# Rescheduling of the recurrent scan's chunk-pair loop: output product, group-norm sums, gate product and convolution sums moved between PSUM banks and engine slots

A Trainium2 kernel in raw Bass, reviewed for correctness before it was run.

## The reference

~~~python
import jax, jax.numpy as jnp
from jax import lax
import numpy as np
D_MODEL = 1024
BATCH = 1
SEQ = 512
DEPTH = 1
CHUNK = 64
MIX_WIDTH = D_MODEL
HEAD_DIM = 64
CONV_WIDTH = MIX_WIDTH // 2
RWKV_WIDTH = MIX_WIDTH - CONV_WIDTH
CONV_GROUPS = CONV_WIDTH // HEAD_DIM
RWKV_HEADS = RWKV_WIDTH // HEAD_DIM
CONV_K = 3
DECAY_LORA = 64
AAA_LORA = 64
GATE_LORA = 128
N_EXPERTS = 32
TOP_K = 4
D_FF = D_MODEL
SWIGLU_LIMIT = 7.0
SWIGLU_ALPHA = 1.702
MOE_BLOCK = 128
NORM_EPS = 1e-5
GN_EPS = HEAD_DIM * 1e-5
CONV_COLS = 3 * CONV_WIDTH
RWKV_COLS = 3 * RWKV_WIDTH + DECAY_LORA + AAA_LORA + GATE_LORA
IN_COLS = CONV_COLS + RWKV_COLS
kernel_name = "hymba_conv_rwkv7_moe_encoder"
def rms_norm(x, g):
    xf = x.astype(jnp.float32)
    y = xf * lax.rsqrt(jnp.mean(xf * xf, axis=-1, keepdims=True) + NORM_EPS)
    return (y * g.astype(jnp.float32)).astype(x.dtype)
def group_rms_norm(y, g, groups):
    lead = y.shape[:-1]
    yf = y.astype(jnp.float32).reshape(*lead, groups, -1)
    yf = yf * lax.rsqrt(jnp.mean(yf * yf, axis=-1, keepdims=True) + NORM_EPS)
    return (yf.reshape(*lead, -1) * g.astype(jnp.float32)).astype(y.dtype)
def token_shift_lerp(p, mu):
    prev = jnp.pad(p, ((0, 0), (1, 0), (0, 0)))[:, :-1]
    return p + (prev - p) * mu
def causal_depthwise_conv(z, w):
    C = z.shape[-1]
    return lax.conv_general_dilated(
        z, w.reshape(CONV_K, 1, C).astype(z.dtype), window_strides=(1,),
        padding=[(CONV_K - 1, 0)], dimension_numbers=("NWC", "WIO", "NWC"),
        feature_group_count=C)
def short_conv_mixer(p, conv_w, conv_norm_g):
    u, b_gate, c_gate = jnp.split(p, 3, axis=-1)
    y = b_gate * causal_depthwise_conv(c_gate * u, conv_w)
    return group_rms_norm(y, conv_norm_g, CONV_GROUPS)
def wkv7_scan(r, w, k, v, kk, a):
    B_, S_, H, N = r.shape
    n_chunks = S_ // CHUNK
    def to_chunks(t):
        return t.reshape(B_, n_chunks, CHUNK, H, N).transpose(1, 2, 0, 3, 4)
    def frame_step(state, inp):
        r_t, w_t, k_t, v_t, kk_t, a_t = inp
        sa = jnp.einsum("bhvk,bhk->bhv", state, -kk_t)
        state = (state * w_t[:, :, None, :]
                 + sa[..., None] * (kk_t * a_t)[:, :, None, :]
                 + v_t[..., None] * k_t[:, :, None, :])
        return state, jnp.einsum("bhvk,bhk->bhv", state, r_t)
    def chunk_step(state, chunk_inp):
        return lax.scan(frame_step, state, chunk_inp)
    state0 = jnp.zeros((B_, H, N, N), jnp.float32)
    _, out = lax.scan(chunk_step, state0, tuple(to_chunks(t) for t in (r, w, k, v, kk, a)))
    return out.transpose(2, 0, 1, 3, 4).reshape(B_, S_, H, N)
def rwkv7_mixer(p, mu, w0, w_up, a0, a_up, g_up, k_k, k_a, r_k, gn_w, gn_b):
    B_, S_, _ = p.shape
    f32 = jnp.float32
    q = token_shift_lerp(p, mu)
    i1 = RWKV_WIDTH
    i2 = 2 * RWKV_WIDTH
    i3 = 3 * RWKV_WIDTH
    i4 = i3 + DECAY_LORA
    i5 = i4 + AAA_LORA
    r, k, v, dw, da, dg = jnp.split(q, [i1, i2, i3, i4, i5], axis=-1)
    w_log = -jax.nn.softplus(-(w0 + jnp.tanh(dw) @ w_up).astype(f32)) - 0.5
    decay = jnp.exp(-jnp.exp(w_log))
    a = jax.nn.sigmoid((a0 + da @ a_up).astype(f32))
    g = jax.nn.sigmoid(dg) @ g_up
    def heads(t):
        return t.astype(f32).reshape(B_, S_, RWKV_HEADS, HEAD_DIM)
    kk = heads(k * k_k)
    kk = kk / jnp.maximum(jnp.linalg.norm(kk, axis=-1, keepdims=True), 1e-12)
    k_mod = k.astype(f32) * (1.0 + (a - 1.0) * k_a.astype(f32))
    r_h, k_h, v_h = heads(r), heads(k_mod), heads(v)
    a_h, w_h = heads(a), heads(decay)
    o = wkv7_scan(r_h, w_h, k_h, v_h, kk, a_h)
    mean = jnp.mean(o, axis=-1, keepdims=True)
    var = jnp.mean(jnp.square(o - mean), axis=-1, keepdims=True)
    o = ((o - mean) * lax.rsqrt(var + GN_EPS)).reshape(B_, S_, RWKV_WIDTH)
    o = o * gn_w.astype(f32) + gn_b.astype(f32)
    bonus = jnp.sum(r_h * k_h * r_k.astype(f32), axis=-1, keepdims=True) * v_h
    o = o + bonus.reshape(B_, S_, RWKV_WIDTH)
    return (o * g.astype(f32)).astype(p.dtype)
def moe_ffn(h, w_router, b_router, w_gu, b_gu, w_down, b_down):
    B_, S_, D = h.shape
    n_tok = B_ * S_
    t = h.reshape(n_tok, D)
    logits = (t @ w_router + b_router).astype(jnp.float32)
    top_logit, top_e = lax.top_k(logits, TOP_K)
    gates = jax.nn.softmax(top_logit, axis=-1)
    n_assign = n_tok * TOP_K
    flat_e = top_e.reshape(n_assign).astype(jnp.int32)
    flat_tok = jnp.arange(n_assign, dtype=jnp.int32) // TOP_K
    order = jnp.argsort(flat_e)
    sorted_e = flat_e[order]
    counts = jnp.bincount(flat_e, length=N_EXPERTS).astype(jnp.int32)
    padded = (counts + MOE_BLOCK - 1) // MOE_BLOCK * MOE_BLOCK
    pad_end = jnp.cumsum(padded)
    pad_start = pad_end - padded
    start = jnp.cumsum(counts) - counts
    rank = jnp.arange(n_assign, dtype=jnp.int32) - start[sorted_e]
    dest = jnp.zeros((n_assign,), jnp.int32).at[order].set(pad_start[sorted_e] + rank)
    n_slots = n_assign + N_EXPERTS * MOE_BLOCK
    n_blocks = n_slots // MOE_BLOCK
    slot_tok = jnp.full((n_slots,), n_tok, jnp.int32).at[dest].set(flat_tok)
    block_e = jnp.minimum(
        jnp.searchsorted(pad_end, jnp.arange(n_blocks, dtype=jnp.int32) * MOE_BLOCK, side="right"),
        N_EXPERTS - 1).astype(jnp.int32)
    t_pad = jnp.concatenate([t, jnp.zeros((1, D), t.dtype)], axis=0)
    xin = t_pad[slot_tok].reshape(n_blocks, MOE_BLOCK, D)
    def expert_block(args):
        xb, e = args
        gu = xb @ w_gu[e] + b_gu[e]
        gate, up = gu[:, :D_FF], gu[:, D_FF:]
        gate = jnp.minimum(gate, SWIGLU_LIMIT)
        up = jnp.clip(up, -SWIGLU_LIMIT, SWIGLU_LIMIT)
        act = (up + 1.0) * (gate * jax.nn.sigmoid(SWIGLU_ALPHA * gate))
        return act @ w_down[e] + b_down[e]
    y_slots = lax.map(expert_block, (xin, block_e)).reshape(n_slots, D)
    y = y_slots[dest].reshape(n_tok, TOP_K, D)
    out = jnp.einsum("tkd,tk->td", y, gates.astype(y.dtype))
    return out.reshape(B_, S_, D)
def setup_inputs(seed: int = 0) -> dict:
    key = jax.random.key(seed)
    ks = jax.random.split(key, 26)
    f32 = jnp.float32
    L = DEPTH
    def nrm(k, shape, scale):
        return jax.random.normal(k, shape, f32) * scale
    def gain(k, shape):
        return 1.0 + 0.02 * jax.random.normal(k, shape, f32)
    return {
        "x": nrm(ks[0], (BATCH, SEQ, D_MODEL), 1.0),
        "w_in": nrm(ks[1], (L, D_MODEL, IN_COLS), D_MODEL ** -0.5),
        "conv_w": nrm(ks[2], (L, CONV_K, CONV_WIDTH), CONV_K ** -0.5),
        "conv_norm_g": gain(ks[3], (L, CONV_WIDTH)),
        "rwkv_mu": jax.random.uniform(ks[4], (L, RWKV_COLS), f32, 0.0, 1.0),
        "w0": jax.random.uniform(ks[5], (L, RWKV_WIDTH), f32, -6.0, 0.0),
        "w_up": nrm(ks[6], (L, DECAY_LORA, RWKV_WIDTH), 0.5 * DECAY_LORA ** -0.5),
        "a0": nrm(ks[7], (L, RWKV_WIDTH), 0.5),
        "a_up": nrm(ks[8], (L, AAA_LORA, RWKV_WIDTH), 0.5 * AAA_LORA ** -0.5),
        "g_up": nrm(ks[9], (L, GATE_LORA, RWKV_WIDTH), GATE_LORA ** -0.5),
        "k_k": 0.85 + 0.05 * jax.random.normal(ks[10], (L, RWKV_WIDTH), f32),
        "k_a": 1.0 + 0.05 * jax.random.normal(ks[11], (L, RWKV_WIDTH), f32),
        "r_k": nrm(ks[12], (L, RWKV_HEADS, HEAD_DIM), 0.1),
        "gn_w": gain(ks[13], (L, RWKV_WIDTH)),
        "gn_b": nrm(ks[14], (L, RWKV_WIDTH), 0.01),
        "w_out": nrm(ks[15], (L, MIX_WIDTH, D_MODEL), MIX_WIDTH ** -0.5),
        "norm_mix_g": gain(ks[16], (L, D_MODEL)),
        "norm_ffn_g": gain(ks[17], (L, D_MODEL)),
        "w_router": nrm(ks[18], (L, D_MODEL, N_EXPERTS), D_MODEL ** -0.5),
        "b_router": nrm(ks[19], (L, N_EXPERTS), 0.01),
        "w_gu": nrm(ks[20], (L, N_EXPERTS, D_MODEL, 2 * D_FF), D_MODEL ** -0.5),
        "b_gu": nrm(ks[21], (L, N_EXPERTS, 2 * D_FF), 0.01),
        "w_down": nrm(ks[22], (L, N_EXPERTS, D_FF, D_MODEL), D_FF ** -0.5),
        "b_down": nrm(ks[23], (L, N_EXPERTS, D_MODEL), 0.01),
        "norm_final_g": gain(ks[24], (D_MODEL,)),
    }
def reference(x, w_in, conv_w, conv_norm_g, rwkv_mu, w0, w_up, a0, a_up, g_up, k_k, k_a, r_k,
              gn_w, gn_b, w_out, norm_mix_g, norm_ffn_g, w_router, b_router, w_gu, b_gu,
              w_down, b_down, norm_final_g):
    for l in range(DEPTH):
        h = rms_norm(x, norm_mix_g[l])
        p = h @ w_in[l]
        y_conv = short_conv_mixer(p[..., :CONV_COLS], conv_w[l], conv_norm_g[l])
        y_rwkv = rwkv7_mixer(p[..., CONV_COLS:], rwkv_mu[l], w0[l], w_up[l], a0[l], a_up[l],
                             g_up[l], k_k[l], k_a[l], r_k[l], gn_w[l], gn_b[l])
        y = jnp.concatenate([y_conv, y_rwkv], axis=-1)
        x = x + y @ w_out[l]
        h = rms_norm(x, norm_ffn_g[l])
        x = x + moe_ffn(h, w_router[l], b_router[l], w_gu[l], b_gu[l], w_down[l], b_down[l])
    return rms_norm(x, norm_final_g)
_drawn_inputs = setup_inputs
def setup_inputs(seed=0):
    import zlib
    import numpy as np
    out = dict(_drawn_inputs(seed))
    spreads = {}
    factors = {'gn_b': 3.642, 'b_gu': 8.0, 'b_down': 8.0, 'norm_final_g': 2.855}
    for name, (base, spread) in spreads.items():
        noise = np.random.default_rng([zlib.crc32(name.encode()), seed]).standard_normal(out[name].shape)
        drawn = base * np.exp(spread * noise) if base else spread * noise
        out[name] = __import__('jax').numpy.asarray(drawn.astype(out[name].dtype))
    for name, factor in factors.items():
        out[name] = (out[name] * factor).astype(out[name].dtype)
    return out
~~~

## The kernel before

This version passed the check below.

Parts that the change does not touch are left out, as marked.

~~~python
import concourse.bass as bass
from concourse import mybir
from contextlib import ExitStack
F32 = mybir.dt.float32
BF16 = mybir.dt.bfloat16
I32 = mybir.dt.int32
ALU = mybir.AluOpType
ACT = mybir.ActivationFunctionType
AX = mybir.AxisListType
P = 128
D = 1024
KD = D // P
T = 512
NT = T // P
NJ = 4
C = 64
NCH = T // C
NCP = NCH // 2
NH = 8
E = 32
TOPK = 4
FF = 1024
SLOTS = P
HALF = SLOTS // 2
EXTRA = 16
NBLK = E + EXTRA
NQ = 26
GQ = 2
NG = NQ // GQ
Q_R, Q_K, Q_V, Q_WA, Q_G, Q_U, Q_B, Q_C = 0, 4, 8, 12, 13, 14, 18, 22
PC_GMIX, PC_GFFN, PC_CW, PC_CG, PC_MU = 0, 8, 16, 28, 32
PC_W0, PC_A0, PC_KK, PC_KA, PC_RK, PC_GNW, PC_GNB, PC_N = 46, 50, 54, 58, 62, 66, 70, 74
(M_ID, M_HEAD, M_STRICT, M_INCL, M_TRI, M_ONE, M_L1UP, M_LEV) = 0, 1, 2, 3, 4, 5, 6, 7
LEVELS = (2, 4, 8, 16, 32)
M_N = M_LEV + len(LEVELS)
EPS = 1e-5
GN_EPS = 64 * 1e-5
DECAY_SCALE = -0.6065306597126334
FAR = 1.0e6
def build(nc, x, w_in, pcol, consts, iota, wa_up, g_up, w_out, w_router, b_router,
          w_gu, b_gu, w_down, b_down, g_final, out):
    h2_dram = nc.dram_tensor("h2_scratch", (T, D), F32, kind="Internal").ap()
    y_dram = nc.dram_tensor("y_scratch", (T * TOPK, D), F32, kind="Internal").ap()
    ctx = ExitStack()
    with ctx:
        def sb(name, shape, dt=F32):
            return ctx.enter_context(nc.sbuf_tensor(name, shape, dt))
        def sem(name):
            return ctx.enter_context(nc.semaphore(name))
# ... lines 50 to 56 left out
        psum = ctx.enter_context(nc.psum_tensor("psum", [P, 8 * 512], F32))
# ... lines 58 to 84 left out
        LL, QB, MT, QK, TI, UI, XI, LB = (mat(n) for n in range(8))
# ... lines 86 to 110 left out
        NS = NT * E
# ... lines 112 to 179 left out
        pool_turns = sem("pool_turns")
        s_gu = [sem(f"gate_up_done{h}") for h in range(2)]
        s_act = [sem(f"act_ready{h}") for h in range(2)]
        fills = {}
        per_bank = [0] * 8
        def plan(name, b):
            per_bank[b] += 1
            fills[name] = (b, per_bank[b])
        LORA_AT, NORM_AT = 8, 10
        NLEV = len(LEVELS)
        for k in range(KD):
            plan(("hT", k), k)
        def between(cp, lev):
            work = []
            if cp > 0 and lev == 0:
                work.append((("var", cp - 1), 5))
            if cp > 0 and lev == 1:
                work.append((("g", cp - 1), 4))
            if cp in (1, 2) and lev in (2, 3):
                work.append((("conv", 2 * (cp - 1) + lev - 2), 5))
            return work
        def after_x2(a):
            return {2: (0,), 3: (1, 2, 3)}.get(a, ())
        for g in range(NG):
            for at_g, kinds in ((LORA_AT, ("w", "a")), (NORM_AT, ("kk", "bonus"))):
                for kind in kinds if g == at_g else ():
                    for j in range(NJ):
                        plan((kind, j), 4 + j)
            for q in range(g * GQ, (g + 1) * GQ):
                plan(("p", q), q % 4)
        for cp in range(NCP):
            for n in range(4):
                plan(("tm", cp, n), n)
            for name, b in (("L1", 4), ("LT", 6), ("MT", 0), ("QB", 2), ("QK", 4)):
                for par in range(2):
                    plan((name, cp, par), b + par)
            if cp > 0:
                plan(("mean", cp - 1), 4)
            for lev in range(NLEV):
                for par in range(2):
                    plan(("X", cp, lev, par), 6 + par)
                for par in range(2):
                    plan(("U", cp, lev, par), 2 + par)
                for name, b in between(cp, lev):
                    plan(name, b)
            plan(("mv", cp), 4)
            plan(("u0", cp), 5)
            plan(("wt", cp), 6)
            for c in (2 * cp, 2 * cp + 1):
                plan(("sa", c), 7)
                if c < NCH - 1:
                    plan(("st", c), c % 2)
            plan(("o", cp), 4)
        last_cp = NCP - 1
        X2_BANK = {0: 6, 1: 0, 2: 2, 3: 6}
        H2_BANK = {0: 4, 1: 0, 2: 4, 3: 2}
        for name, b in ((("mean", last_cp), 4), (("x2", 0, 0), 6), (("var", last_cp), 5), (("x2", 0, 1), 7),
                        (("g", last_cp), 4)):
            plan(name, b)
        for a in range(NT):
            if a > 0:
                for n in range(2):
                    plan(("x2", a, n), X2_BANK[a] + n)
            if a > 1:
                for m in after_x2(a):
# ... lines 245 to 247 left out
        for b, name in ((6, "lg"), (7, "rank"), (0, "cnt")):
            plan((name,), b)
        def fill(name):
            b, n = fills[name]
            if n > 1:
                nc.tensor.wait_ge(free[b], n - 1)
            return b
        def filled(eng, name):
            b, n = fills[name]
            eng.wait_ge(full[b], n)
            return b
        def slot(h):
            return (h % 2) * 4 + h // 2
        def flat(t):
# ... lines 262 to 331 left out
        def _(pool):
# ... lines 333 to 337 left out
            pool.drain().then_inc(init_done, 1)
            def conv(j):
                u, bg, z = pT[:, Q_U + j, :], pT[:, Q_B + j, :], pT[:, Q_C + j, :]
                pool.drain()
# ... lines 342 to 352 left out
                pool.drain()
                pool.tensor_tensor(z, u, u, ALU.mult).then_inc(conv_y, 1)
            def conv_norm(j):
                pool.wait_ge(conv_inv, j + 1)
                u, z = pT[:, Q_U + j, :], pT[:, Q_C + j, :]
                pool.drain()
# ... lines 359 to 365 left out
            for cp in range(NCP):
# ... lines 367 to 370 left out
                        filled(pool, ("X", cp, lev - 1, 1))
                    m = mats[:, M_LEV + lev:M_LEV + lev + 1, :].to_broadcast((P, NH, P))
                    pool.tensor_tensor(LB, LL, m, ALU.mult).then_inc(lb_ready, 1)
                    if lev < 2 and 2 * cp + lev < NCH - 1:
                        c = 2 * cp + lev
                        if c >= 2:
                            pool.wait_ge(st_ready, c - 1)
                        pool.tensor_tensor(pcm[c % 2], head_ones.rearrange("p (o v) -> p o v", o=1).to_broadcast((P, NJ, P)),
                                           pend[:, :, c:c + 1].to_broadcast((P, NJ, P)), ALU.mult).then_inc(pcm_ready, 1)
                if cp < 2:
                    for j in (2 * cp, 2 * cp + 1):
                        conv(j)
                if cp in (1, 2):
                    for j in (2 * cp - 2, 2 * cp - 1):
                        conv_norm(j)
            pool.wait_ge(ld_bias, 96)
            for n in range(3):
                rows = slice(n * E, (n + 1) * E)
                pool.drain()
                pool.tensor_copy(bparts[rows, :], bstage[rows, :])
            for rnd in range(1, 3):
                for n in range(rnd, 3):
                    rows = slice(n * E, (n + 1) * E)
                    pool.drain()
                    pool.tensor_tensor(bstage[rows, :], bstage[rows, :], bparts[rows, :], ALU.subtract)
                    pool.drain()
# ... lines 397 to 400 left out
            def gather(halves):
                src = h2_dram.rearrange("t (f n) -> (t f) n", f=2) if halves else h2_dram
                pool.indirect_dma_start(xg[:, 0:D // 2] if halves else xg, None, src,
                                        bass.IndirectOffsetOnAxis(ap=rown[:, 0:1], axis=0),
                                        bounds_check=src.shape[0] - 1, oob_is_err=False).then_inc(s_gath, 16)
            def scatter(halves):
                dst = y_dram.rearrange("t (f n) -> (t f) n", f=2) if halves else y_dram
                pool.indirect_dma_start(dst, bass.IndirectOffsetOnAxis(ap=rowc[:, 0:1], axis=0),
                                        yb[:, 0:D // 2] if halves else yb, None,
                                        bounds_check=dst.shape[0] - 1, oob_is_err=False).then_inc(s_scat, 16)
            def pool_block(i):
                pool.wait_ge(s_row, i + 3)
# ... lines 413 to 449 left out
        def _(act):
# ... lines 451 to 454 left out
            for a in range(NT):
# ... lines 456 to 458 left out
                nc.scalar.activation(rs[:, a:a + 1], ssq[:, a:a + 1], ACT.Sqrt, scale=1.0 / D,
                                     bias=eps_c).then_inc(root_done, 1)
            act.wait_ge(ld_par, 96)
            for k in range(1, KD, 2):
                b = filled(act, ("hT", k))
                nc.scalar.activation(hT[:, k, :], bank(b), ACT.Copy, scale=col(PC_GMIX + k)).then_inc(free[b], 1)
            def evacuate_p(q):
                b = filled(act, ("p", q))
                nc.scalar.activation(pT[:, q, :], bank(b), ACT.Copy).then_inc(free[b], 1)
                act.drain().then_inc(p_ready, 1)
            act.wait_ge(root_done, NT)
# ... lines 470 to 472 left out
            nc.scalar.activation(pT[0:64, Q_WA, :], pT[0:64, Q_WA, :], ACT.Tanh)
            nc.scalar.activation(pT[:, Q_G, :], pT[:, Q_G, :], ACT.Sigmoid).then_inc(lora_in, 1)
            for q in range(Q_G + 2, GQ * LORA_AT):
                evacuate_p(q)
            for kind, dst, bias_at, done in (("w", ldec, PC_W0, sig_ready), ("a", bt, PC_A0, a_ready)):
                for j in range(NJ):
                    b = filled(act, (kind, j))
                    nc.scalar.activation(dst[:, j, :], bank(b), ACT.Sigmoid, bias=col(bias_at + j)).then_inc(free[b], 1)
                act.drain().then_inc(done, 1)
            act.wait_ge(kr_ready, 1)
# ... lines 483 to 488 left out
            for j in range(NJ):
                b = filled(act, ("kk", j))
                nc.scalar.activation(dbuf[:, j, :], bank(b), ACT.Sqrt).then_inc(free[b], 1)
            act.drain().then_inc(kkroot_ready, 1)
            act.wait_ge(kmod_ready, 1)
            nc.scalar.activation(e2, cdec, ACT.Exp, scale=-1.0)
            for q in range(GQ * NORM_AT, NQ):
                evacuate_p(q)
                if q == NQ - 3:
                    act.wait_ge(e1_free, 1)
                    nc.scalar.activation(dbuf, cdec, ACT.Exp).then_inc(e_ready, 1)
            def cols3(t, cp):
                return t[:, :, cp * P:(cp + 1) * P]
            def bank3(b):
                return bank(b).rearrange("p (j t) -> p j t", j=NJ)
            def scan_squares(cp):
                act.wait_ge(centred, cp + 1)
                nc.scalar.activation(cols3(tmpo, cp), cols3(oT, cp), ACT.Square).then_inc(gnsq_ready, 1)
            def scan_root(cp):
                b = filled(act, ("var", cp))
                nc.scalar.activation(cols3(tmpo, cp), bank3(b), ACT.Sqrt, scale=1.0 / 64, bias=gneps_c).then_inc(free[b], 1)
                act.drain().then_inc(gnroot_ready, 1)
            for cp in range(NCP):
                for n, dst in ((2, ktm), (3, vtm)):
                    b = filled(act, ("tm", cp, n))
                    nc.scalar.activation(dst, bank(b), ACT.Copy).then_inc(free[b], 1)
                act.drain().then_inc(tm_ready, 2)
                for par in range(2):
                    b = filled(act, ("L1", cp, par))
                    nc.scalar.activation(LL[:, par * 4:par * 4 + 4, :], bank3(b), ACT.Copy).then_inc(free[b], 1)
                act.drain().then_inc(l_ready, 1)
                for lev in range(NLEV):
                    for par in range(2):
                        b = filled(act, ("X", cp, lev, par))
                        nc.scalar.activation(XI[:, par * 4:par * 4 + 4, :], bank3(b), ACT.Copy).then_inc(free[b], 1)
                        act.drain().then_inc(x_ready, 1)
                    if cp > 0 and lev == 0:
                        scan_squares(cp - 1)
                    if cp > 0 and lev == 1:
                        scan_root(cp - 1)
                    for (name, *rest), _ in between(cp, lev):
                        if name == "conv":
                            b = filled(act, ("conv", rest[0]))
                            nc.scalar.activation(pT[:, Q_C + rest[0], :], bank(b), ACT.Sqrt, scale=1.0 / 64,
                                                 bias=eps_c).then_inc(free[b], 1)
                            act.drain().then_inc(conv_root, 1)
                for name, dst, done in (("mv", mv, mv_ready), ("wt", wt, wt_ready), ("u0", u0, u0_ready)):
                    b = filled(act, (name, cp))
                    nc.scalar.activation(dst, bank(b), ACT.Copy).then_inc(free[b], 1)
                    act.drain().then_inc(done, 1)
                b = filled(act, ("o", cp))
                nc.scalar.activation(cols3(oT, cp), bank3(b), ACT.Copy).then_inc(free[b], 1)
                act.drain().then_inc(o_ready, 1)
            scan_squares(last_cp)
            scan_root(last_cp)
            for a in range(NT):
                act.wait_ge(x2_ready, a + 1)
                nc.scalar.activation(h2[:, a, :], xr[:, a, :], ACT.Square, accum_out=ssq[:, a:a + 1])
                act.drain()
                nc.scalar.activation(rs[:, a:a + 1], ssq[:, a:a + 1], ACT.Sqrt, scale=1.0 / D,
                                     bias=eps_c).then_inc(root2_done, 1)
            act.wait_ge(shift_ready, 1)
            nc.scalar.activation(gate, t_b, ACT.Exp).then_inc(exp_ready, 1)
# ... lines 552 to 555 left out
            def act_block(i):
                small = act.value_load(ints[0:1, bass.ds(i + 32, 1)], min_val=0, max_val=1)
                with act.If(small > 0):
# ... lines 559 to 567 left out
                    act.wait_ge(s_scat, 16 * i + 16)
                    nc.scalar.activation(yb[:, 0:512], bank(4), ACT.Copy, scale=gcur).then_inc(s_y, 1)
                with act.Else():
                    for h in range(2):
# ... lines 572 to 578 left out
                    act.wait_ge(s_scat, 16 * i + 16)
                    nc.scalar.activation(yb, psum[:, 4 * 512:6 * 512], ACT.Copy, scale=gcur).then_inc(s_y, 1)
            act.wait_ge(routed, 1)
            n_extra = act.value_load(ints[0:1, EXTRA:EXTRA + 1], min_val=0, max_val=EXTRA - 1)
# ... lines 583 to 587 left out
            for a in range(NT):
# ... lines 589 to 592 left out
                nc.scalar.activation(rs[:, a:a + 1], ssq[:, a:a + 1], ACT.Sqrt, scale=1.0 / D,
                                     bias=eps_c).then_inc(root3_done, 1)
        @block.vector
        def _(dve):
# ... lines 597 to 617 left out
            for k in range(0, KD, 2):
                b = filled(dve, ("hT", k))
                ts(hT[:, k, :], bank(b), col(PC_GMIX + k), None, ALU.mult).then_inc(free[b], 1)
            dve.drain().then_inc(hT_ready, 1)
            for q0, n in ((Q_R, 4), (Q_K, 4), (Q_V, 4), (Q_WA, 2)):
# ... lines 623 to 661 left out
            for j in range(NJ):
                b = filled(dve, ("bonus", j))
                tt(bonus[:, j, :], bank(b), pT[:, Q_V + j, :], ALU.mult).then_inc(free[b], 1)
            dve.wait_ge(e_ready, 1)
            dve.drain()
# ... lines 667 to 671 left out
            dve.drain().then_inc(cm_ready, 1)
            def cols3(t, cp):
                return t[:, :, cp * P:(cp + 1) * P]
            def bank3(b):
# ... lines 676 to 678 left out
            def scan_centre(cp):
                b = filled(dve, ("mean", cp))
                dve.wait_ge(o_ready, cp + 1)
                stt(cols3(oT, cp), bank3(b), -1.0 / 64, cols3(oT, cp), ALU.mult, ALU.add).then_inc(free[b], 1)
                dve.drain().then_inc(centred, 1)
            def scan_unit(cp):
                o, d = cols3(oT, cp), cols3(tmpo, cp)
                dve.wait_ge(gnroot_ready, cp + 1)
                nc.vector.reciprocal(d, d)
                dve.drain()
                tt(o, o, d, ALU.mult)
                dve.drain()
            def scan_gain(cp):
                o = cols3(oT, cp)
                tt(o, o, per_channel(PC_GNW), ALU.mult)
                dve.drain()
                tt(o, o, per_channel(PC_GNB), ALU.add)
                dve.drain()
            def scan_gate(cp):
                o = cols3(oT, cp)
                tt(o, o, cols3(bonus, cp), ALU.add)
                dve.drain()
                b = filled(dve, ("g", cp))
                tt(cols3(pT[:, Q_R:Q_R + NJ, :], cp), bank3(b), o, ALU.mult).then_inc(free[b], 1)
                dve.drain().then_inc(y_ready, 1)
            def masked(dst, b, m):
                return tt(dst, bank(b).rearrange("p (s t) -> p s t", s=4),
                          mats[:, m:m + 1, :].to_broadcast((P, 4, P)), ALU.mult)
            ident8 = mats[:, M_ID:M_ID + 1, :].to_broadcast((P, NH, P))
            def transposed(hs):
                return nc.vector.transpose(TI[:, hs, :].rearrange("p s t -> p (s t)"),
                                           UI[:, hs, :].rearrange("p s t -> p (s t)"))
            for cp in range(NCP):
                for n, dst in ((0, atm), (1, btm)):
                    b = filled(dve, ("tm", cp, n))
                    nc.vector.tensor_copy(dst, bank(b)).then_inc(free[b], 1)
                dve.drain().then_inc(tm_ready, 2)
                for par in range(2):
                    b = filled(dve, ("LT", cp, par))
                    masked(UI[:, par * 4:par * 4 + 4, :], b, M_L1UP).then_inc(free[b], 1)
                dve.drain()
                tt(UI, UI, ident8, ALU.add)
# ... lines 721 to 723 left out
                for name, dst, m in (("MT", MT, M_STRICT), ("QB", QB, M_INCL), ("QK", QK, M_INCL)):
                    for par in range(2):
                        b = filled(dve, (name, cp, par))
                        masked(dst[:, par * 4:par * 4 + 4, :], b, m).then_inc(free[b], 1)
                dve.drain().then_inc(m_ready, 1)
                if cp > 0:
                    scan_centre(cp - 1)
                for lev in range(NLEV):
                    for par in range(2):
                        hs = slice(par * 4, par * 4 + 4)
                        b = filled(dve, ("U", cp, lev, par))
                        tt(UI[:, hs, :], UI[:, hs, :], bank3(b), ALU.add).then_inc(free[b], 1)
                        dve.drain().then_inc(u_ready, 1)
                    if lev < NLEV - 1:
                        for par in range(2):
                            transposed(slice(par * 4, par * 4 + 4))
                            dve.drain().then_inc(t_ready, 1)
                    if cp > 0 and lev > 1:
                        (scan_unit, scan_gain, scan_gate)[lev - 2](cp - 1)
                    for (name, *rest), _ in between(cp, lev - 1):
                        if name == "conv":
                            dve.wait_ge(conv_root, rest[0] + 1)
                            z = pT[:, Q_C + rest[0], :]
                            nc.vector.reciprocal(z, z).then_inc(conv_inv, 1)
                for c in (2 * cp, 2 * cp + 1):
                    rows = slice((c % 2) * C, (c % 2) * C + C)
                    b = filled(dve, ("sa", c))
                    dve.wait_ge(u0_ready, cp + 1)
                    tt(sa[rows, :], psum[rows, b * 512:(b + 1) * 512], u0[rows, :], ALU.add).then_inc(free[b], 1)
                    dve.drain().then_inc(sa_ready, 1)
                    if c == NCH - 1:
                        break
                    b = filled(dve, ("st", c))
                    tt(tmp_state, bank(b).rearrange("p (j v) -> p j v", j=NJ), state[c % 3], ALU.add).then_inc(free[b], 1)
                    dve.drain()
                    dve.wait_ge(pcm_ready, c + 1)
                    tt(state[(c + 1) % 3], tmp_state, pcm[c % 2], ALU.mult)
                    dve.drain().then_inc(st_ready, 1)
            scan_centre(last_cp)
            for part in (scan_unit, scan_gain, scan_gate):
                part(last_cp)
            dve.wait_ge(ld_xr, 16 * NT)
            dve.wait_ge(ld_par, 96)
            def residual(a):
                for n in range(2):
                    b = filled(dve, ("x2", a, n))
                    xs = xr[:, a, n * 512:(n + 1) * 512]
                    tt(xs, xs, bank(b), ALU.add).then_inc(free[b], 1)
                dve.drain().then_inc(x2_ready, 1)
            def second_norm(a):
                dve.wait_ge(root2_done, a + 1)
                nc.vector.reciprocal(rs[:, a:a + 1], rs[:, a:a + 1])
                dve.drain()
                ts(h2[:, a, :], xr[:, a, :], rs[:, a:a + 1], None, ALU.mult).then_inc(h2_ready, 1)
            def h2_gain(a):
                for n in range(2):
                    b = filled(dve, ("h2T", a, n))
                    tt(h2T[:, 4 * n:4 * n + 4, a * P:(a + 1) * P], bank3(b),
                       pc[:, PC_GFFN + 4 * n:PC_GFFN + 4 * n + 4].rearrange("p (k o) -> p k o", o=1)
                       .to_broadcast((P, 4, P)), ALU.mult).then_inc(free[b], 1)
                dve.drain().then_inc(h2T_ready, 1)
            def logits_bias(a):
                b = filled(dve, ("lgT", a))
                ts(lgts[:, a * P:(a + 1) * P], psum[0:E, b * 512:b * 512 + P], brt, None, ALU.add).then_inc(free[b], 1)
                dve.drain().then_inc(lgT_ready, 1)
            residual(0)
# ... lines 790 to 803 left out
            b = filled(dve, ("lg",))
            nc.vector.tensor_copy(lg, bank(b, 0, NS).rearrange("p (a e) -> p a e", a=NT)).then_inc(free[b], 1)
            dve.drain()
            for a in range(NT):
# ... lines 808 to 840 left out
            b = filled(dve, ("rank",))
            nc.vector.tensor_copy(rank, bank(b, 0, NS).rearrange("p (a e) -> p a e", a=NT)).then_inc(free[b], 1)
            b = filled(dve, ("cnt",))
            sums = bank(b, 0, NS).rearrange("p (a e) -> p a e", a=NT)
            dve.drain()
            tt(rank[:, 1:, :], rank[:, 1:, :], sums[:, 0:NT - 1, :], ALU.add)
            nc.vector.tensor_copy(cnt, sums[:, NT - 1, :]).then_inc(free[b], 1)
            dve.drain()
            nc.vector.memset(b_neg, 0.0)
# ... lines 850 to 1028 left out
        def _(pe):
# ... lines 1030 to 1032 left out
            for a in range(NT):
                pe.wait_ge(h_ready, a + 1)
                for k in range(KD):
                    last = nc.tensor.transpose(bank(k, a * P, (a + 1) * P), xa[:, a, k * P:(k + 1) * P], ident)
                    if a == NT - 1:
                        last.then_inc(full[fill(("hT", k))], 1)
            for b in range(KD):
                pe.wait_ge(free[b], 1)
            def head_sums(kind, j, src):
                b = fill((kind, j))
                mm(bank(b), head_ones, src, start=True, stop=True).then_inc(full[b], 1)
            def scan_sums(kind, cp, src):
                b = fill((kind, cp))
                mm(bank(b), head_ones, src[:, :, cp * P:(cp + 1) * P], start=True, stop=True).then_inc(full[b], 1)
            def gate_product(cp):
                b = fill(("g", cp))
                for j in range(NJ):
                    last = mm(bank(b, j * P, (j + 1) * P), wup[:, 1, j * P:(j + 1) * P],
                              pT[:, Q_G, cp * P:(cp + 1) * P], start=True, stop=True)
                last.then_inc(full[b], 1)
            for g in range(NG):
                if g == LORA_AT:
                    pe.wait_ge(lora_in, 1)
                    for kind, rows in (("w", slice(0, 64)), ("a", slice(64, 128))):
                        for j in range(NJ):
                            b = fill((kind, j))
                            mm(bank(b), wup[rows, 0, j * P:(j + 1) * P], pT[rows, Q_WA, :], start=True,
                               stop=True).then_inc(full[b], 1)
                if g == NORM_AT:
                    pe.wait_ge(kksq_ready, 1)
# ... lines 1063 to 1068 left out
                for q in range(g * GQ, (g + 1) * GQ):
# ... lines 1070 to 1073 left out
                    if q % GQ == GQ - 1:
                        pe.drain().then_inc(w_used[g % 4], 1)
                    last.then_inc(full[b], 1)
            rt_, kt_, v_ = pT[:, Q_R:Q_R + 4, :], pT[:, Q_K:Q_K + 4, :], pT[:, Q_V:Q_V + 4, :]
            pe.wait_ge(cm_ready, 1)
            pe.wait_ge(init_done, 2)
            for cp in range(NCP):
                cols = slice(cp * P, (cp + 1) * P)
                for n, src in enumerate((at, bt, kt_, v_)):
                    b = fill(("tm", cp, n))
                    for j in range(NJ):
                        last = nc.tensor.transpose(bank(b, j * P, (j + 1) * P), src[:, j, cols], ident)
                    last.then_inc(full[b], 1)
                for name, left, right in (("L1", at, bt), ("LT", bt, at), ("MT", kt_, at), ("QB", bt, rt_),
                                          ("QK", kt_, rt_)):
                    for par in range(2):
                        b = fill((name, cp, par))
                        ch = slice(par * 64, par * 64 + 64)
                        for j in range(NJ):
                            last = mm(bank(b, j * P, (j + 1) * P), left[ch, j, cols], right[ch, j, cols],
                                      start=True, stop=True)
                        last.then_inc(full[b], 1)
                if cp > 0:
                    scan_sums("mean", cp - 1, oT)
                for lev in range(NLEV):
                    pe.wait_ge(lb_ready, cp * NLEV + lev + 1)
                    for par in range(2):
                        pe.wait_ge(u_ready, cp * 2 * (NLEV + 1) + 2 * lev + (2 if lev == 0 else par + 1))
                        b = fill(("X", cp, lev, par))
                        for j in range(NJ):
                            s = par * 4 + j
                            last = mm(bank(b, j * P, (j + 1) * P), LB[:, s, :], UI[:, s, :], start=True, stop=True)
                        last.then_inc(full[b], 1)
                    for par in range(2):
                        pe.wait_ge(t_ready, cp * 2 * NLEV + 2 * lev + (2 if lev == 0 else par + 1))
                        pe.wait_ge(x_ready, 2 * (cp * NLEV + lev) + par + 1)
                        b = fill(("U", cp, lev, par))
                        for j in range(NJ):
                            s = par * 4 + j
                            last = mm(bank(b, j * P, (j + 1) * P), TI[:, s, :], XI[:, s, :], start=True, stop=True)
                        last.then_inc(full[b], 1)
                    for (name, n), _ in between(cp, lev):
                        if name == "var":
                            pe.wait_ge(gnsq_ready, n + 1)
                            scan_sums("var", n, tmpo)
                        elif name == "g":
                            gate_product(n)
                        else:
                            pe.wait_ge(conv_y, n + 1)
                            head_sums("conv", n, pT[:, Q_C + n, :])
                pe.wait_ge(m_ready, cp + 1)
                pe.wait_ge(tm_ready, 4 * cp + 4)
                b = fill(("mv", cp))
                for h in range(NH):
                    last = mm(bank(b, h * 64, h * 64 + 64), MT[:, slot(h), :], vtm[:, h * 64:h * 64 + 64],
                              start=True, stop=True)
                last.then_inc(full[b], 1)
                pe.wait_ge(u_ready, (cp + 1) * 2 * (NLEV + 1))
                b = fill(("wt", cp))
                for h in range(NH):
                    last = mm(psum[(h % 2) * 64:(h % 2) * 64 + 64, b * 512 + (h // 2) * P:b * 512 + (h // 2 + 1) * P],
                              atm[:, h * 64:h * 64 + 64], UI[:, slot(h), :], start=True, stop=True)
                last.then_inc(full[b], 1)
                pe.wait_ge(mv_ready, cp + 1)
                b = fill(("u0", cp))
                for h in range(NH):
                    last = mm(bank(b, h * 64, h * 64 + 64), UI[:, slot(h), :], mv[:, h * 64:h * 64 + 64],
                              start=True, stop=True)
                last.then_inc(full[b], 1)
                pe.wait_ge(wt_ready, cp + 1)
                for c in (2 * cp, 2 * cp + 1):
                    rc = (c % 2) * C
                    rows = slice(rc, rc + C)
                    if c > 0:
                        pe.wait_ge(st_ready, c)
                    b = fill(("sa", c))
                    for j in range(NJ):
                        last = mm(psum[rows, b * 512 + j * P:b * 512 + (j + 1) * P],
                                  wt[:, j * P + rc:j * P + rc + C], state[c % 3][:, j, :], start=True, stop=True)
                    last.then_inc(full[b], 1)
                    pe.wait_ge(sa_ready, c + 1)
                    if c == NCH - 1:
                        break
                    b = fill(("st", c))
                    for j in range(NJ):
                        js = slice(j * P, (j + 1) * P)
                        mm(bank(b, j * P, (j + 1) * P), ktm[rows, js], vtm[rows, js], start=True, stop=False)
                        last = mm(bank(b, j * P, (j + 1) * P), btm[rows, js], sa[rows, js], start=False, stop=True)
                    last.then_inc(full[b], 1)
                b = fill(("o", cp))
                for j in range(NJ):
                    for par in range(2):
                        h = 2 * j + par
                        o_h = psum[par * 64:par * 64 + 64, b * 512 + j * P:b * 512 + (j + 1) * P]
                        mm(o_h, sa[:, h * 64:h * 64 + 64], QB[:, slot(h), :], start=True, stop=False,
                           skip_group_check=True)
                        mm(o_h, vtm[:, h * 64:h * 64 + 64], QK[:, slot(h), :], start=False, stop=False,
                           skip_group_check=True)
                    for c in (2 * cp, 2 * cp + 1):
                        off = b * 512 + j * P + (c % 2) * C
                        last = mm(psum[:, off:off + C], state[c % 3][:, j, :], rt_[:, j, c * C:(c + 1) * C],
                                  start=False, stop=True, skip_group_check=True)
                last.then_inc(full[b], 1)
            def project(a, n):
                b = fill(("x2", a, n))
                for k in range(KD):
                    last = mm(bank(b), y_tiles[k][:, a * P:(a + 1) * P], wout_sb[:, k, n * 512:(n + 1) * 512],
                              start=(k == 0), stop=(k == KD - 1))
                last.then_inc(full[b], 1)
            pe.wait_ge(o_ready, NCP)
            scan_sums("mean", last_cp, oT)
            pe.wait_ge(ld_wout, 16)
            pe.wait_ge(conv_done, NJ)
            pe.wait_ge(y_ready, last_cp)
            project(0, 0)
            pe.wait_ge(gnsq_ready, NCP)
            scan_sums("var", last_cp, tmpo)
            project(0, 1)
            gate_product(last_cp)
            def transpose_h2(a):
                pe.wait_ge(h2_ready, a + 1)
                for n in range(2):
                    b = fill(("h2T", a, n))
                    for k in range(4):
                        kk = 4 * n + k
                        last = nc.tensor.transpose(bank(b, k * P, (k + 1) * P), h2[:, a, kk * P:(kk + 1) * P], ident)
                    last.then_inc(full[b], 1)
            def logits(a):
                pe.wait_ge(h2T_ready, a + 1)
                b = fill(("lgT", a))
                for k in range(KD):
                    last = mm(psum[0:E, b * 512:b * 512 + P], wr_sb[:, k, :], h2T[:, k, a * P:(a + 1) * P],
                              start=(k == 0), stop=(k == KD - 1))
                last.then_inc(full[b], 1)
            pe.wait_ge(ld_wr, 16)
            for a in range(1, NT):
# ... lines 1210 to 1218 left out
            for a in range(NT):
                last = nc.tensor.transpose(bank(b, a * E, (a + 1) * E), lgts[:, a * P:(a + 1) * P],
                                           mats[0:E, M_ID, 0:E])
            last.then_inc(full[b], 1)
            pe.wait_ge(sel_ready, 1)
            for name, left, right in (("rank", mats[:, M_TRI, :], sel), ("cnt", ones, psel)):
                b = fill((name,))
                mm(bank(b, 0, NS), left, flat(right), start=True, stop=True).then_inc(full[b], 1)
            def small(i):
                return pe.value_load(ints[0:1, bass.ds(i + 32, 1)], min_val=0, max_val=1)
# ... lines 1229 to 1389 left out
def kernel(x, w_in, conv_w, conv_norm_g, rwkv_mu, w0, w_up, a0, a_up, g_up, k_k, k_a, r_k, gn_w, gn_b, w_out,
# ... lines 1391 to 1418 left out
    aps = {n: nc.dram_tensor(f"in_{n}", a.shape, mybir.dt.from_np(a.dtype), kind="ExternalInput").ap()
           for n, a in arrays.items()}
    out = nc.dram_tensor("out_y", (T, D), F32, kind="ExternalOutput").ap()
# ... lines 1422 to 1425 left out
~~~

## The change

The change shortens the serial part of each chunk pair by giving TensorE useful work while it waits for VectorE in the state recurrence. The scan output is accumulated in bank 4 across the chunk steps. The frame products with `vtm` and the state products go in early, and only the `sa` product is left for the end. The convolution sums and the gate product move out of the inversion levels into the chunk steps. The per-pair group-norm work on VectorE is regrouped around the recurrence, and the mean sum moves to bank 0.

~~~diff
--- before.py
+++ after.py
@@ -188,17 +188,10 @@
         LORA_AT, NORM_AT = 8, 10
         NLEV = len(LEVELS)
         for k in range(KD):
             plan(("hT", k), k)
-        def between(cp, lev):
-            work = []
-            if cp > 0 and lev == 0:
-                work.append((("var", cp - 1), 5))
-            if cp > 0 and lev == 1:
-                work.append((("g", cp - 1), 4))
-            if cp in (1, 2) and lev in (2, 3):
-                work.append((("conv", 2 * (cp - 1) + lev - 2), 5))
-            return work
+        def conv_sums_in(cp):
+            return (2 * cp - 2, 2 * cp - 1) if cp in (1, 2) else ()
         def after_x2(a):
             return {2: (0,), 3: (1, 2, 3)}.get(a, ())
         for g in range(NG):
             for at_g, kinds in ((LORA_AT, ("w", "a")), (NORM_AT, ("kk", "bonus"))):
@@ -213,24 +206,28 @@
             for name, b in (("L1", 4), ("LT", 6), ("MT", 0), ("QB", 2), ("QK", 4)):
                 for par in range(2):
                     plan((name, cp, par), b + par)
             if cp > 0:
-                plan(("mean", cp - 1), 4)
+                plan(("mean", cp - 1), 0)
             for lev in range(NLEV):
                 for par in range(2):
                     plan(("X", cp, lev, par), 6 + par)
                 for par in range(2):
                     plan(("U", cp, lev, par), 2 + par)
-                for name, b in between(cp, lev):
-                    plan(name, b)
+                if cp > 0 and lev == 0:
+                    plan(("var", cp - 1), 5)
             plan(("mv", cp), 4)
             plan(("u0", cp), 5)
             plan(("wt", cp), 6)
+            plan(("o", cp), 4)
             for c in (2 * cp, 2 * cp + 1):
                 plan(("sa", c), 7)
                 if c < NCH - 1:
                     plan(("st", c), c % 2)
-            plan(("o", cp), 4)
+            for j in conv_sums_in(cp):
+                plan(("conv", j), 6)
+            if cp > 0:
+                plan(("g", cp - 1), 5)
         last_cp = NCP - 1
         X2_BANK = {0: 6, 1: 0, 2: 2, 3: 6}
         H2_BANK = {0: 4, 1: 0, 2: 4, 3: 2}
         for name, b in ((("mean", last_cp), 4), (("x2", 0, 0), 6), (("var", last_cp), 5), (("x2", 0, 1), 7),
@@ -379,10 +376,10 @@
                                            pend[:, :, c:c + 1].to_broadcast((P, NJ, P)), ALU.mult).then_inc(pcm_ready, 1)
                 if cp < 2:
                     for j in (2 * cp, 2 * cp + 1):
                         conv(j)
-                if cp in (1, 2):
-                    for j in (2 * cp - 2, 2 * cp - 1):
+                if cp >= 2:
+                    for j in conv_sums_in(cp - 1):
                         conv_norm(j)
             pool.wait_ge(ld_bias, 96)
             for n in range(3):
                 rows = slice(n * E, (n + 1) * E)
@@ -525,18 +522,16 @@
                     if cp > 0 and lev == 0:
                         scan_squares(cp - 1)
                     if cp > 0 and lev == 1:
                         scan_root(cp - 1)
-                    for (name, *rest), _ in between(cp, lev):
-                        if name == "conv":
-                            b = filled(act, ("conv", rest[0]))
-                            nc.scalar.activation(pT[:, Q_C + rest[0], :], bank(b), ACT.Sqrt, scale=1.0 / 64,
-                                                 bias=eps_c).then_inc(free[b], 1)
-                            act.drain().then_inc(conv_root, 1)
                 for name, dst, done in (("mv", mv, mv_ready), ("wt", wt, wt_ready), ("u0", u0, u0_ready)):
                     b = filled(act, (name, cp))
                     nc.scalar.activation(dst, bank(b), ACT.Copy).then_inc(free[b], 1)
                     act.drain().then_inc(done, 1)
+                for j in conv_sums_in(cp):
+                    b = filled(act, ("conv", j))
+                    nc.scalar.activation(pT[:, Q_C + j, :], bank(b), ACT.Sqrt, scale=1.0 / 64, bias=eps_c).then_inc(free[b], 1)
+                    act.drain().then_inc(conv_root, 1)
                 b = filled(act, ("o", cp))
                 nc.scalar.activation(cols3(oT, cp), bank3(b), ACT.Copy).then_inc(free[b], 1)
                 act.drain().then_inc(o_ready, 1)
             scan_squares(last_cp)
@@ -687,16 +682,14 @@
                 nc.vector.reciprocal(d, d)
                 dve.drain()
                 tt(o, o, d, ALU.mult)
                 dve.drain()
-            def scan_gain(cp):
+            def scan_gate(cp):
                 o = cols3(oT, cp)
                 tt(o, o, per_channel(PC_GNW), ALU.mult)
                 dve.drain()
                 tt(o, o, per_channel(PC_GNB), ALU.add)
                 dve.drain()
-            def scan_gate(cp):
-                o = cols3(oT, cp)
                 tt(o, o, cols3(bonus, cp), ALU.add)
                 dve.drain()
                 b = filled(dve, ("g", cp))
                 tt(cols3(pT[:, Q_R:Q_R + NJ, :], cp), bank3(b), o, ALU.mult).then_inc(free[b], 1)
@@ -737,15 +730,10 @@
                     if lev < NLEV - 1:
                         for par in range(2):
                             transposed(slice(par * 4, par * 4 + 4))
                             dve.drain().then_inc(t_ready, 1)
-                    if cp > 0 and lev > 1:
-                        (scan_unit, scan_gain, scan_gate)[lev - 2](cp - 1)
-                    for (name, *rest), _ in between(cp, lev - 1):
-                        if name == "conv":
-                            dve.wait_ge(conv_root, rest[0] + 1)
-                            z = pT[:, Q_C + rest[0], :]
-                            nc.vector.reciprocal(z, z).then_inc(conv_inv, 1)
+                if cp > 0:
+                    scan_unit(cp - 1)
                 for c in (2 * cp, 2 * cp + 1):
                     rows = slice((c % 2) * C, (c % 2) * C + C)
                     b = filled(dve, ("sa", c))
                     dve.wait_ge(u0_ready, cp + 1)
@@ -758,11 +746,16 @@
                     dve.drain()
                     dve.wait_ge(pcm_ready, c + 1)
                     tt(state[(c + 1) % 3], tmp_state, pcm[c % 2], ALU.mult)
                     dve.drain().then_inc(st_ready, 1)
+                if cp > 0:
+                    scan_gate(cp - 1)
+                for j in conv_sums_in(cp):
+                    dve.wait_ge(conv_root, j + 1)
+                    nc.vector.reciprocal(pT[:, Q_C + j, :], pT[:, Q_C + j, :]).then_inc(conv_inv, 1)
             scan_centre(last_cp)
-            for part in (scan_unit, scan_gain, scan_gate):
-                part(last_cp)
+            scan_unit(last_cp)
+            scan_gate(last_cp)
             dve.wait_ge(ld_xr, 16 * NT)
             dve.wait_ge(ld_par, 96)
             def residual(a):
                 for n in range(2):
@@ -1111,17 +1104,11 @@
                         for j in range(NJ):
                             s = par * 4 + j
                             last = mm(bank(b, j * P, (j + 1) * P), TI[:, s, :], XI[:, s, :], start=True, stop=True)
                         last.then_inc(full[b], 1)
-                    for (name, n), _ in between(cp, lev):
-                        if name == "var":
-                            pe.wait_ge(gnsq_ready, n + 1)
-                            scan_sums("var", n, tmpo)
-                        elif name == "g":
-                            gate_product(n)
-                        else:
-                            pe.wait_ge(conv_y, n + 1)
-                            head_sums("conv", n, pT[:, Q_C + n, :])
+                    if cp > 0 and lev == 0:
+                        pe.wait_ge(gnsq_ready, cp)
+                        scan_sums("var", cp - 1, tmpo)
                 pe.wait_ge(m_ready, cp + 1)
                 pe.wait_ge(tm_ready, 4 * cp + 4)
                 b = fill(("mv", cp))
                 for h in range(NH):
@@ -1140,8 +1127,23 @@
                     last = mm(bank(b, h * 64, h * 64 + 64), UI[:, slot(h), :], mv[:, h * 64:h * 64 + 64],
                               start=True, stop=True)
                 last.then_inc(full[b], 1)
                 pe.wait_ge(wt_ready, cp + 1)
+                o_bank = fill(("o", cp))
+                def out_of_state(c):
+                    for j in range(NJ):
+                        off = o_bank * 512 + j * P + (c % 2) * C
+                        mm(psum[:, off:off + C], state[c % 3][:, j, :], rt_[:, j, c * C:(c + 1) * C],
+                           start=False, stop=False, skip_group_check=True)
+                def out_of_frames(left, right, start):
+                    for h in range(NH):
+                        last = mm(psum[(h % 2) * 64:(h % 2) * 64 + 64, o_bank * 512 + h // 2 * P:o_bank * 512 + h // 2 * P + P],
+                                  left[:, h * 64:h * 64 + 64], right[:, slot(h), :], start=start, stop=not start,
+                                  skip_group_check=True)
+                    return last
+                def conv_sum(j):
+                    pe.wait_ge(conv_y, j + 1)
+                    head_sums("conv", j, pT[:, Q_C + j, :])
                 for c in (2 * cp, 2 * cp + 1):
                     rc = (c % 2) * C
                     rows = slice(rc, rc + C)
                     if c > 0:
@@ -1150,8 +1152,14 @@
                     for j in range(NJ):
                         last = mm(psum[rows, b * 512 + j * P:b * 512 + (j + 1) * P],
                                   wt[:, j * P + rc:j * P + rc + C], state[c % 3][:, j, :], start=True, stop=True)
                     last.then_inc(full[b], 1)
+                    if c == 2 * cp:
+                        out_of_frames(vtm, QK, True)
+                    out_of_state(c)
+                    if c > 2 * cp:
+                        for j in conv_sums_in(cp)[1:]:
+                            conv_sum(j)
                     pe.wait_ge(sa_ready, c + 1)
                     if c == NCH - 1:
                         break
                     b = fill(("st", c))
@@ -1159,22 +1167,14 @@
                         js = slice(j * P, (j + 1) * P)
                         mm(bank(b, j * P, (j + 1) * P), ktm[rows, js], vtm[rows, js], start=True, stop=False)
                         last = mm(bank(b, j * P, (j + 1) * P), btm[rows, js], sa[rows, js], start=False, stop=True)
                     last.then_inc(full[b], 1)
-                b = fill(("o", cp))
-                for j in range(NJ):
-                    for par in range(2):
-                        h = 2 * j + par
-                        o_h = psum[par * 64:par * 64 + 64, b * 512 + j * P:b * 512 + (j + 1) * P]
-                        mm(o_h, sa[:, h * 64:h * 64 + 64], QB[:, slot(h), :], start=True, stop=False,
-                           skip_group_check=True)
-                        mm(o_h, vtm[:, h * 64:h * 64 + 64], QK[:, slot(h), :], start=False, stop=False,
-                           skip_group_check=True)
-                    for c in (2 * cp, 2 * cp + 1):
-                        off = b * 512 + j * P + (c % 2) * C
-                        last = mm(psum[:, off:off + C], state[c % 3][:, j, :], rt_[:, j, c * C:(c + 1) * C],
-                                  start=False, stop=True, skip_group_check=True)
-                last.then_inc(full[b], 1)
+                    if c == 2 * cp:
+                        for j in conv_sums_in(cp)[:1]:
+                            conv_sum(j)
+                        if cp > 0:
+                            gate_product(cp - 1)
+                out_of_frames(sa, QB, False).then_inc(full[o_bank], 1)
             def project(a, n):
                 b = fill(("x2", a, n))
                 for k in range(KD):
                     last = mm(bank(b), y_tiles[k][:, a * P:(a + 1) * P], wout_sb[:, k, n * 512:(n + 1) * 512],
~~~

## The check

The check is the build for the chip, then a run in the instruction-level simulator with its race detector on. The run must end, and the outputs must be finite and agree with the reference within bounds. The ways it can end:

A. it passes
B. a data race: two accesses to the same memory (SBUF, PSUM or DRAM) that nothing orders, a PSUM bank conflict among them
C. a semaphore race: a wait that different increments can meet, or an increment or clear that is not ordered with a wait and can change what the wait sees
D. deadlock or hang: instructions wait on each other for ever, whether the build finds the cycle, the simulator stops, or the run times out
E. NaN or inf turns up in an output or on the way
F. wrong values: finite, but they differ from the reference by more than the check allows
G. a read of memory that was never written or still holds another tile's data, or an access out of bounds
H. the build refuses the kernel: no space, an operand or instruction that the hardware rules do not allow, or a check of the builder such as low-precision accumulation
I. the chip stops the program with an error

## The review, before the run

**Output accumulation in bank 4 (least trust).** The old code ran one `j` at a time: on partitions 0–63 and then on 64–127 a `start=True` matmul followed by an accumulating one, then the other accumulating matmuls for those columns, then the next `j`. The new code calls `out_of_frames(vtm, QK, True)` first. That issues eight `start=True` matmuls, h = 0..7, all into bank 4, and `out_of_state(c)` follows with `start=False`.

The Trainium skill's page "PSUM — Partial Sum Buffer" says a starting matmul clears the written-bits of the whole 2 KiB bank on the quadrants it writes, leaving the data. A later non-starting matmul overwrites wherever the bit is clear.

Worked through:
- h=0 sets columns 0–127 on partitions 0–63.
- h=2 starts in the same bank and quadrants, so it clears those bits and sets 128–255.
- h=4 and h=6 do the same. The odd heads repeat this on partitions 64–127.
- After h=7, only columns 384–511 (j=3) have bits set.
- `out_of_state(2*cp)` writes columns `j*128`..`j*128+63`. For j = 0, 1, 2 the bits are clear, so it replaces the `vtm`·`QK` product. For j=3 it adds.
- `out_of_state(2*cp+1)` does the same to the other 64 columns of each `j`.
- `out_of_frames(sa, QB, False)` then adds correctly onto what remains.

Heads 0–5 of 8 therefore lose their `vtm`·`QK` term in every chunk pair. In chunk 0 the initial state is zero, so those heads keep only the `sa` term. Every element is written, so the values stay finite. `skip_group_check=True` turns off the guard on such groups. The error passes through group norm and `w_out` into the router, so it is far from rounding. The `st` fill is safe, because each `j` completes its pair before the next start.

**Plan order against PE order, per bank and per pair.**
- Bank 0: tm, MT, mean, st.
- Bank 4: L1, QK, mv, o.
- Bank 5: L1, QK, var, u0, g.
- Bank 6: LT, five X, wt, then up to two conv.
- Bank 7: LT, five X, two sa.
- PE fills each bank in that order, and each fill has exactly one `free` increment.

**`oT` before the mean.** PE has no explicit `o_ready` wait inside the loop. However, `fill(("L1", cp, 0))` on bank 4 waits for ACT's free of `o(cp-1)`, which completes the write to `oT`. Safe.

**Bank 4 held open.** `o_bank = fill(("o", cp))` waits for mv to be evacuated. No other engine touches bank 4 until `full[o_bank]` is raised. No bank conflict.

**`state[c % 3]`.** `out_of_state(c)` follows the `st_ready` wait for c. DVE overwrites that buffer only after `st(c+2)`, which PE issues later. Safe.

**`sa`, `vtm`, `QK`, `QB`.** `tm_ready`, `m_ready` and both `sa_ready` waits precede their uses. The `break` at c=7 leaves the final product outside the loop, so it still runs.

**Convolution chain.**
- Pool produces `conv_y` for j=0,1 in pair 0 and for j=2,3 in pair 1. PE consumes them in pairs 1 and 2.
- ACT evacuates after u0, DVE inverts at the pair's end, and Pool normalises in pairs 2 and 3.
- `conv_done` still reaches 4. The second conv fill waits for ACT to free the first, and ACT needs nothing later from PE to do so.

**Gate and `y`.** g(cp-1) waits for u0's free. `scan_gate` overwrites the `Q_R` columns of pair cp-1 only after PE has finished with them. `y_ready` reaches 3 before `project(0, 0)`.

**Deadlock.** DVE waits for g only after serving both chunks. ACT takes conv before o, and PE issues both conv sums before closing o. No cycle.

**Shapes.** `h//2*P` and `(h%2)*64` give the same placement as the old `j` and `par`.

Chances: A 9%, B 2%, C 1%, D 2%, E 1%, F 82%, G 1%, H 2%, I 0%.

Forecast: F

## The result

The version gave wrong values.

~~~text
output 0 (1, 512, 1024): relative error 3.306e-01 (under 2e-2 is asked for); farthest at (0, 6, 577): 4.968328475952148 for -3.121344804763794
~~~

## The repair

A later version passed the same check. Against the failing version:

~~~diff
--- before.py
+++ after.py
@@ -1131,19 +1131,19 @@
                 o_bank = fill(("o", cp))
                 def out_of_state(c):
                     for j in range(NJ):
                         off = o_bank * 512 + j * P + (c % 2) * C
                         mm(psum[:, off:off + C], state[c % 3][:, j, :], rt_[:, j, c * C:(c + 1) * C],
                            start=False, stop=False, skip_group_check=True)
                 def out_of_frames(left, right, start):
                     for h in range(NH):
                         last = mm(psum[(h % 2) * 64:(h % 2) * 64 + 64, o_bank * 512 + h // 2 * P:o_bank * 512 + h // 2 * P + P],
-                                  left[:, h * 64:h * 64 + 64], right[:, slot(h), :], start=start, stop=not start,
+                                  left[:, h * 64:h * 64 + 64], right[:, slot(h), :], start=start and h < 2, stop=not start,
                                   skip_group_check=True)
                     return last
                 def conv_sum(j):
                     pe.wait_ge(conv_y, j + 1)
                     head_sums("conv", j, pT[:, Q_C + j, :])
                 for c in (2 * cp, 2 * cp + 1):
                     rc = (c % 2) * C
                     rows = slice(rc, rc + C)
                     if c > 0:
~~~

## Why

**The fault.** `out_of_frames(vtm, QK, True)` issues eight matmuls into bank 4, one per head, each with `start=start`, so all eight start a group. Head h writes columns `h // 2 * P` onward, on partitions 0–63 for even h and 64–127 for odd h. After each one, earlier heads still need additions.

The Trainium skill's "PSUM — Partial Sum Buffer" page says that a starting matmul clears the written-bits of the whole 2 KiB bank on every 32-partition quadrant it writes. The data stay. A later non-starting matmul overwrites where the bit is clear and adds where it is set.

On partitions 0–63 the order is:

- h=0 writes columns 0–127 and sets their bits.
- h=2 starts, clears those bits, and sets 128–255.
- h=4 clears again and sets 256–383.
- h=6 clears again and sets 384–511.

Odd heads do the same on partitions 64–127. At the end, only columns 384–511, which hold heads 6 and 7, have their bits set.

`out_of_state(c)` then writes with `start=False` into 64 columns of each j. For j = 0, 1, 2 the bits are clear, so the state product replaces the `vtm`·`QK` product. For j = 3 it adds. The second chunk does the same with the other 64 columns of each j. `out_of_frames(sa, QB, False)` finds every bit set and adds correctly.

Six of the eight heads therefore lose the `vtm`·`QK` term in every chunk pair. Every element is written, so the result is finite. The tool reports a relative error of 3.306e-01 against a bound of 2e-2. Its farthest element is at token 6, inside the first chunk of 64 tokens, where the reference's state starts at zero, so that heads 0–5 are left with the `sa` product there.

**Why the old code was right.** It also put several `start=True` matmuls in one bank. However, it finished all matmuls of one j before starting the next. A later start cleared bits that no further matmul relied on. The change hoisted the starts away from their accumulations and kept the per-head flag. `skip_group_check=True` stood on these matmuls before and after, and the build raised no objection.

**The repair.** The only changed expression is `start=start and h < 2`. Heads 0 and 1 start, one for each half of the partitions, and between them they clear the whole bank over all four quadrants. Heads 2 to 7 find their bits clear, so they overwrite old data and set their own bits without clearing anyone else's. Every later matmul then adds. This cures the fault, because the lost products now stay in the sum. The `stop` expression is unchanged.

No other line differs between the failing version and the later one, which passed. The bank moves, the convolution sums, the gate product and the regrouped vector work have nothing to do with the failure.

**Not settled.** The bodies of `mm` and of the setup code are left out, so the mapping of `start` to the clearing flag rests on its use and on the repair. No run shows the scan output itself. How much of the 3.306e-01 is direct error and how much comes from tokens routed to other experts is not run.

## On a chip

The fault would do harm on a chip: the Trainium skill's "PSUM — Partial Sum Buffer" page reports, as measured on trn2, that a second starting matmul in the same bank and quadrant makes the first group's next accumulation overwrite its partial sum, with no error raised. The kernel would finish with wrong numbers that only a comparison with a reference catches. It was not run on a chip.

## The review in hindsight

The review was right in letter and cause. The deciding step was to follow the written-bits head by head through `out_of_frames(vtm, QK, True)` instead of treating each head's columns as a separate accumulator. That showed that "only columns 384–511 (j=3) have bits set" when `out_of_state` begins, and that heads 0–5 lose one product.

Comparing it with the old loop, which finished one `j` before starting the next, explains why the same `start=True` flag had been harmless before. The same reasoning correctly cleared the `st` fill. The review gave no size for the error beyond "far from rounding". The run supplied it.

The other suspicions it closed (bank order, the held bank 4, the state buffers, the convolution chain) agree with the repaired version, which passed with all of those lines unchanged.

## What to carry to other kernels

When matmuls of several accumulation groups share a PSUM bank, list them in issue order and track which columns still have their written-bits set after each start. Disjoint columns do not protect a group, because a start clears the whole bank on the quadrants it writes. A reordering that moves the starts ahead of the accumulations needs its start flags worked out again. Where groups stay open together, check that the start stands on the first matmul issued in each bank and quadrant and on no later one, and that the later groups, which rely on the cleared bits to overwrite, use columns of their own; or, on trn2 only, that a VectorE memset sets the region to 0 first and no matmul there has a start. Take special care where `skip_group_check=True` is set, since here the build accepted the kernel and only the comparison with the reference showed the error.
